# A change to a kernel

A Trainium2 kernel in raw Bass. Each change is traced through the code before it is run; then its result is given, and at the end why.

## The inputs

From the reference program:

~~~python
D_MODEL = 1024
BATCH = 1
SEQ = 2048
DEPTH = 1
M_HEADS = 4
M_DH = D_MODEL // 8
M_W = M_HEADS * M_DH
M_CHUNK = 64
CONV_K = 4
F_HEADS = 8
F_DH = D_MODEL // 16
F_W = F_HEADS * F_DH
Q_BLOCK = 128
D_MIX = M_W + F_W
EPS = 1e-6
SPLITS = (M_W, M_W, M_W, M_W, M_W, M_HEADS, M_HEADS,
          F_W, F_W, F_W, F_W, F_HEADS)
SPLIT_IDX = [int(s) for s in np.cumsum(SPLITS)[:-1]]
D_IN = int(sum(SPLITS))
kernel_name = "hymba_mlstm_fox_adaln_layer"
_drawn_inputs = setup_inputs
def setup_inputs(seed: int = 0) -> dict:
    key = jax.random.key(seed)
    ks = jax.random.split(key, 16)
    f32 = jnp.float32
    x = jax.random.normal(ks[0], (BATCH, SEQ, D_MODEL), f32)
    c = jax.random.normal(ks[1], (BATCH, D_MODEL), f32)
    norm_g = 1.0 + 0.02 * jax.random.normal(ks[2], (DEPTH, D_MODEL), f32)
    w_ada = 0.5 * D_MODEL ** -0.5 * jax.random.normal(ks[3], (DEPTH, D_MODEL, 3 * D_MODEL), f32)
    b_ada = 0.02 * jax.random.normal(ks[4], (DEPTH, 3 * D_MODEL), f32)
    w_in = D_MODEL ** -0.5 * jax.random.normal(ks[5], (DEPTH, D_MODEL, D_IN), f32)
    conv_w = CONV_K ** -0.5 * jax.random.normal(ks[6], (DEPTH, CONV_K, 2 * M_W), f32)
    conv_b = 0.01 * jax.random.normal(ks[7], (DEPTH, 2 * M_W), f32)
    b_igate = 0.1 * jax.random.normal(ks[8], (DEPTH, M_HEADS), f32)
    b_fgate_m = (jnp.linspace(3.0, 6.0, M_HEADS, dtype=f32)[None, :]
                 + 0.1 * jax.random.normal(ks[9], (DEPTH, M_HEADS), f32))
    mlstm_norm_g = 1.0 + 0.02 * jax.random.normal(ks[10], (DEPTH, M_W), f32)
    b_fgate_f = (jnp.linspace(1.0, 5.0, F_HEADS, dtype=f32)[None, :]
                 + 0.1 * jax.random.normal(ks[11], (DEPTH, F_HEADS), f32))
    fox_qnorm_g = 1.0 + 0.02 * jax.random.normal(ks[12], (DEPTH, F_DH), f32)
    fox_knorm_g = 1.0 + 0.02 * jax.random.normal(ks[13], (DEPTH, F_DH), f32)
    w_out = D_MIX ** -0.5 * jax.random.normal(ks[14], (DEPTH, D_MIX, D_MODEL), f32)
    return {"x": x, "c": c, "norm_g": norm_g, "w_ada": w_ada, "b_ada": b_ada,
            "w_in": w_in, "conv_w": conv_w, "conv_b": conv_b, "b_igate": b_igate,
            "b_fgate_m": b_fgate_m, "mlstm_norm_g": mlstm_norm_g, "b_fgate_f": b_fgate_f,
            "fox_qnorm_g": fox_qnorm_g, "fox_knorm_g": fox_knorm_g, "w_out": w_out}
def setup_inputs(seed=0):
    import zlib
    import numpy as np
    out = dict(_drawn_inputs(seed))
    spreads = {}
    factors = {'norm_g': 6.396,
     'b_ada': 2.937,
     'conv_b': 64.0,
     'b_igate': 64.0,
     'mlstm_norm_g': 29.023,
     'fox_qnorm_g': 8.0,
     'fox_knorm_g': 8.0}
    for name, (base, spread) in spreads.items():
        noise = np.random.default_rng([zlib.crc32(name.encode()), seed]).standard_normal(out[name].shape)
        drawn = base * np.exp(spread * noise) if base else spread * noise
        out[name] = __import__('jax').numpy.asarray(drawn.astype(out[name].dtype))
    for name, factor in factors.items():
        out[name] = (out[name] * factor).astype(out[name].dtype)
    return out
~~~

## The kernel

This version passes the check below. Parts that the changes do not touch are left out, as marked.

~~~python
import math
from contextlib import ExitStack
import concourse.bass as bass
from concourse import mybir
F32 = mybir.dt.float32
F32R = mybir.dt.float32r
ALU = mybir.AluOpType
ACT = mybir.ActivationFunctionType
AX_X = mybir.AxisListType.X
P = 128
D_MODEL = 1024
SEQ = 2048
EPS = 1e-6
KT = D_MODEL // P
TT = SEQ // P
NB = 512
TB = SEQ // NB
M_HEADS, M_DH = 4, 128
F_HEADS, F_DH = 8, 64
M_W, F_W = M_HEADS * M_DH, F_HEADS * F_DH
CONV_K = 4
M_GATES = 5 * M_W
F_Q = M_GATES + 2 * M_HEADS
F_GATES = F_Q + 4 * F_W
D_IN = F_GATES + F_HEADS
# ... lines 26 to 29 left out
ADA_ROWS = (CONV_K + 1) * 2 * M_HEADS + 2 + M_HEADS
# ... lines 31 to 33 left out
A_FV, A_MV, A_MO, A_MQ, A_MK, A_MZ, A_FZ = (i * M_HEADS for i in range(7))
COL_G, COL_WS, COL_EM = range(3)
NORM_GAIN = (CONV_K + 1) * 2 * M_HEADS + 2
# ... lines 37 to 40 left out
ROW_I, ROW_F, ROW_FF = 0, 32, 64
ROW_LOW = 16
GATE_ROWS = ROW_FF + ROW_LOW + F_HEADS
def modulate_and_project(nc, block, a, scratch, keep, fox):
    with ExitStack() as ctx:
# ... lines 46 to 48 left out
            return ctx.enter_context(nc.semaphore("a_" + name))
        params, qk_gain = keep["params"], keep["qk_gain"]
        w_land, w_hi, w_lo = keep["w_in_land"], keep["w_in_hi"], keep["w_in_lo"]
        h_hi = sb("h_hi", [P, KT, SEQ], F32R)
        with nc.sbuf_tensor("a_ada_rows", [P, KT, SEQ], F32) as ada_land:
            pass
        h_lo = sb("h_lo", [P, KT, SEQ], F32R)
        ident = keep["ident"]
# ... lines 57 to 68 stand in the diff
            RING = 4
            PIECES = ((0, 2), (2, 4), (4, 6), (6, 7), (7, 8))
            PAIRS_OF_TILES = TT // 2
            ring = [u_copy[:, 0], u_copy[:, 1], work[:, :], stage[:, 1]]
            ON_ACT = 2
            ada_rows = [ada_land[:, k, :] for k in range(KT)]
            ada_sum = stage[:, 0, :]
            x_pairs = [slot.rearrange("p (t d) -> p t d", t=2) for slot in ring]
            G_PAIRS = NB // P // 2
            c_rows = keep["modulated"][0:KT, 0, P:2 * P]
            c_cols = lsb("c_cols", [P, KT])
            one = lsb("one", [P, 1])
            scale = lsb("scale", [P, KT])
            gain = lsb("gain", [P, KT])
            shift = lsb("shift", [P, KT])
            sumsq = lsb("sumsq", [P, TT])
            rms = lsb("rms", [P, TT])
            rstd = lsb("rstd", [P, TT])
            squares = keep["squares"]
            unused = [squares[:, :, :], h_hi[:, KT - 2:, SEQ - NB:]]
            modulated = keep["modulated"]
            gate_sum = modulated[:, :, :].rearrange("p i n -> p (i n)")
            ps_h = [ps_u[:, 1, i, :] for i in range(2)]
# ... lines 92 to 98 stand in the diff
            wg_landed = sem("wg_landed")
            piece_landed = [sem(f"piece_landed{i}") for i in range(3)] + ada_landed
            ada_added = sem("ada_added")
            mod_psum = sem("mod_psum")
            x_scaled_act = sem("x_scaled_act")
            zeroed = sem("zeroed")
            eps_ready = sem("eps_ready")
            ident_ready = sem("ident_ready")
# ... lines 107 to 117 left out
            xt_psum = sem("xt_psum")
            h_hi_ready = sem("h_hi_ready")
            modulated_ready = sem("modulated_ready")
            split_done = sem("split_done")
            gates_psum = sem("gates_psum")
            gates_taken = sem("gates_taken")
# ... lines 124 to 127 left out
            HC = M_HEADS * CHUNKS
            assert F_HEADS * CHUNKS == P and CHUNK == P
# ... lines 130 to 133 left out
            neg_before = lsb("neg_before", [P, 1])
            m_col = lsb("m_col", [HC, 1])
            m_ends = lsb("m_ends", [M_HEADS, 2, CHUNKS])
            f_ends = lsb("f_ends", [F_HEADS, CHUNKS])
            m_next = lsb("m_next", [M_HEADS, CHUNKS + 1])
            f_next = lsb("f_next", [F_HEADS, CHUNKS + 1])
            decay = lsb("decay", [M_HEADS, CHUNKS])
            to_turn = pre_low[0:HC]
            hi_ready = sem("w_hi_ready")
            w_split = sem("w_split")
            wg_split = sem("wg_split")
            u_psum = sem("u_psum")
# ... lines 146 to 171 left out
            G = M_HEADS
            LOADS = ((2, 3 * G - 2, F_Q + 2 * P), (3 * G, 2 * G, 2 * M_W), (5 * G, 2 * G, 0), (7 * G, G, 4 * M_W),
                     (8 * G, G, F_Q + 3 * F_W))
# ... lines 175 to 177 left out
            PARTS = [slice(0, (TB - 1) * NB), slice((TB - 1) * NB, SEQ)]
            fox["after"] = {"u_psum": u_psum, "half_free": half_free, "stored": stored, "w_split": w_split,
# ... lines 180 to 182 left out
            def _(sp):
                ada_view = a["w_ada"][0].rearrange("(k p) n -> p k n", p=P)
                def load_piece(q):
                    first, end = PIECES[q]
                    sp.dma_start(ada_land[:, first:end, :], ada_view[:, first:end, 0:2 * D_MODEL]
                                 ).then_inc(piece_landed[q], 16)
                def load_x(i):
                    sp.dma_start(x_pairs[i % RING], a["x"][0, i * 2 * P:(i + 1) * 2 * P, :].rearrange("(t p) d -> p t d", p=P)
                                 ).then_inc(ring_landed[i % RING], 16)
# ... lines 192 to 211 stand in the diff
                for first, count, column in LOADS:
                    if first == TURN + G:
                        sp.wait_ge(stored, (TURN + 1) * 16)
                        load_ada(0)
                        load_ada(1)
                        for i in range(count):
                            if 2 <= i + 1 < KT:
                                sp.wait_ge(gate_added, i)
                                load_ada(i + 1)
                            sp.wait_ge(w_split, first + i - 1)
                            load_w(i % 2, column + i * P)
                        continue
                    with sp.Fori(0, count // 2) as n:
                        for par in range(2):
                            sp.wait_ge(w_split, n * 2 + par + first - 1)
                            load_w(par, (n * 2 + par) * P + column)
# ... lines 228 to 234 left out
                sp.wait_ge(w_split, END)
                for c in range(2):
                    load_fox_neg_f(sp, scratch, fox, 0, c)
                sp.wait_ge(u_psum, END)
# ... lines 239 to 244 left out
            def _(pool):
# ... lines 246 to 255 left out
                for h in range(HEADS_IN_TILE):
                    part = slice(h * F_DH, (h + 1) * F_DH)
                    pool.dma_start(par_rows[40:41, part], a["fox_qnorm_g"][:, :]).then_inc(param_landed, 16)
                    pool.dma_start(par_rows[41:42, part], a["fox_knorm_g"][:, :]).then_inc(param_landed, 16)
                pool.dma_start(par_rows[42:46, :],
                               a["mlstm_norm_g"].rearrange("b (j p) -> (b j) p", p=P)).then_inc(param_landed, 16)
                for i, row in enumerate((a["b_ada"][0:1, D_MODEL:2 * D_MODEL], a["b_ada"][0:1, 0:D_MODEL], a["norm_g"])):
                    pool.dma_start(par_rows[ADA_ROWS + i * KT:ADA_ROWS + (i + 1) * KT, :],
                                   row.rearrange("b (j p) -> (b j) p", p=P)).then_inc(param_landed, 16)
                for row, heads, name in ((ROW_I, M_HEADS, "b_igate"), (ROW_F, M_HEADS, "b_fgate_m"),
                                         (ROW_FF, F_HEADS, "b_fgate_f")):
                    pool.dma_start(gate_bias[row:row + heads, :], a[name].rearrange("b h -> h b")).then_inc(param_landed, 16)
                pool.affine_select(out=keep["mask"][:, :], in_=keep["mask"][:, :], compare_op=ALU.is_ge, fill=MASKED, base=0,
                                   pattern=[[-1, P]], channel_multiplier=1).then_inc(mask_ready, 1)
                for h in range(HEADS_IN_TILE):
                    part = slice(h * F_DH, (h + 1) * F_DH)
                    pool.wait_ge(ident_ready, h + 1)
                    pool.memset(head_mean[part, part].bitcast(F32), 1.0 / F_DH).then_inc(ident_ready, 1)
                pool.wait_ge(ident_ready, 1 + HEADS_IN_TILE)
                pool.wait_ge(finished, 1 + 2)
                pool.dma_start(scratch["gate_rows"], stage[0:GATE_ROWS, 0, :]).then_inc(stored, 16)
# ... lines 277 to 279 left out
                with pool.Fori(0, (TURN - NORM)) as n:
                    store(scratch["qkT"][:, bass.ds(n * P, P), :].rearrange("s p c -> p s c"), n + NORM, stage[:, :, :])
                def store_array(j):
                    store(scratch["arrays"][(j - TURN) * P:(j - TURN + 1) * P, :], j, stage[:, 0, :])
# ... lines 284 to 294 left out
                for kind, row, heads in ((FF, ROW_FF, F_HEADS), (F, ROW_F, M_HEADS), (I, ROW_I, M_HEADS)):
                    for buf, first in ((pre, row), (pre_low, row + ROW_LOW)):
                        pool.dma_start(buf[0:heads * CHUNKS, kind, :], scratch["gate_rows"][first:first + heads, :].rearrange(
# ... lines 298 to 331 left out
                with pool.Fori(2 * G, END - TURN - 1) as n:
                    store(scratch["arrays"][bass.ds(n * P, P), :], n + TURN, stage[:, 0, :])
                def store_last_tile():
                    for i, cols in enumerate(PARTS):
                        store(scratch["arrays"][(END - TURN - 1) * P:(END - TURN) * P, cols], END - 1 + i, stage[:, 0, cols])
                fox["store_last_tile"] = store_last_tile
            @block.vector
            def _(dve):
                dve.sem_inc(finished, 2)
                def split_w(par, n, j):
                    if n is not None:
                        dve.wait_ge(w_landed[par], n * 16)
                    dve.tensor_copy(w_hi[:, par], w_land[:, par]).then_inc(hi_ready, 1)
                    dve.wait_ge(hi_ready, j + 1)
                    dve.tensor_sub(w_lo[:, par], w_land[:, par], w_hi[:, par].bitcast(F32)).then_inc(w_split, 1)
                dve.memset(keep["eps"][:, :], EPS).then_inc(eps_ready, 1)
                dve.memset(w_gates[:, :, :].bitcast(F32), 0.0).then_inc(wg_split, 1)
# ... lines 349 to 353 left out
                def normalize(i):
                    inverse(i)
                    dve.wait_ge(rstd_ready, i + 1)
                    for t in range(2):
                        dve.tensor_scalar(x_pairs[i % RING][:, t], x_pairs[i % RING][:, t], rstd[:, 2 * i + t:2 * i + t + 1], None,
                                          ALU.mult).then_inc(x_scaled, 1)
                def split_h(b, k):
                    at = b * KT + k
                    cols = slice(b * NB, (b + 1) * NB)
                    dve.wait_ge(modulated_ready, at + 1)
                    dve.tensor_copy(h_hi[:, k, cols], modulated[:, k % 2]).then_inc(h_hi_ready, 1)
                    dve.wait_ge(h_hi_ready, at + 1)
                    dve.tensor_sub(h_lo[:, k, cols], modulated[:, k % 2], h_hi[:, k, cols].bitcast(F32)
                                   ).then_inc(split_done, 1)
# ... lines 368 to 370 left out
                inverse(1)
                dve.wait_ge(c_ready, 1)
                for q, (first, end) in enumerate(PIECES):
                    dve.wait_ge(piece_landed[q], 16)
                    for k in range(first, end):
                        if k == 0:
                            dve.tensor_scalar(ada_sum, ada_rows[k], c_cols[:, k:k + 1], None, ALU.mult).then_inc(ada_added, 1)
                        else:
# ... lines 379 to 394 stand in the diff
                inverse(3)
                dve.wait_ge(mod_psum, 1)
                dve.tensor_add(scale[:, :], ps_mod[:, 0:KT], params[:, ADA_ROWS:ADA_ROWS + KT]).then_inc(scale_ready, 1)
                dve.tensor_add(shift[:, :], ps_mod[:, KT:2 * KT], params[:, ADA_ROWS + KT:ADA_ROWS + 2 * KT]
                               ).then_inc(mod_ready, 1)
                dve.wait_ge(scale_ready, 1)
# ... lines 401 to 409 stand in the diff
                        split_w(1, 1, 1)
                dve.wait_ge(gates_taken, TB)
                dve.sem_inc(half_free, 1)
                dve.sem_inc(u_psum, 1)
                def begin(par, n, j, split=True):
                    dve.wait_ge(u_psum, j + 2)
                    if split:
                        split_w(par, n + 2, j + 2)
                def flat(par):
                    return ps_u[:, par].rearrange("p b n -> p (b n)")
                dve.wait_ge(gain_ready, 1)
                with dve.Fori(0, (TURN - NORM) // 2) as n:
                    for par in range(2):
# ... lines 423 to 425 left out
                        for b in range(TB):
                            cols = slice(b * NB, (b + 1) * NB)
                            dve.wait_ge(means_psum, j * TB + b)
                            dve.tensor_copy(squares[:, 0], work[:, cols]).then_inc(squares_hi, 1)
                            dve.wait_ge(squares_hi, j * TB + b + 1)
                            dve.tensor_sub(squares[:, 1], work[:, cols], squares[:, 0].bitcast(F32)).then_inc(squares_split, 1)
# ... lines 432 to 437 left out
                        dve.tensor_copy(stage[:, 0, :].bitcast(F32R), u_copy[:, par, :]).then_inc(stage_hi, 1)
                        dve.wait_ge(stage_hi, j + 1)
                        dve.tensor_sub(stage[:, 1, :].bitcast(F32R), u_copy[:, par, :],
                                       stage[:, 0, :]).then_inc(finished, 1)
                def turned(par, n, j):
# ... lines 443 to 445 left out
                    dve.tensor_copy(stage[:, 0, :], flat(par)).then_inc(finished, 1)
# ... lines 447 to 449 left out
                    if 0 <= k < KT:
                        dve.wait_ge(ada_landed[k % 2], (k // 2 + 2) * 16)
                        piece = stage[:, 1, k % 2 * D_MODEL:(k % 2 + 1) * D_MODEL]
# ... lines 453 to 476 left out
                def gate_carries():
# ... lines 478 to 480 left out
                    dve.tensor_tensor_scan(out=f_next[:, 1:], data0=ones[0:F_HEADS, 0:CHUNKS], data1=f_ends[:, :],
# ... lines 482 to 512 left out
                for kind, factor in ((0, 1.0), (1, float(M_DH) ** -0.5)):
                    with dve.Fori(0, G // 2) as n:
                        for par in range(2):
# ... lines 516 to 529 left out
                            dve.scalar_tensor_tensor(out=stage[:, 0, :], in0=work[:, :], scalar=factor,
                                                     in1=stage[:, 1, :], op0=ALU.mult, op1=ALU.mult).then_inc(finished, 1)
                def silu(par, n, j, split):
# ... lines 533 to 535 left out
                    dve.tensor_mul(stage[:, 0, :], flat(par), work[:, :]).then_inc(finished, 1)
# ... lines 537 to 542 left out
                def last_silu(i):
                    cols = PARTS[i]
# ... lines 545 to 547 left out
                    dve.tensor_mul(stage[:, 0, cols], flat(1)[:, cols], work[:, cols]).then_inc(finished, 1)
                fox["last_silu"] = last_silu
            @block.tensor
            def _(pe):
                def project(par, j, hi, lo, post=(), blocks=range(TB), between={}):
                    for k in range(KT):
# ... lines 554 to 556 left out
                        for b in blocks:
                            cols = slice(b * NB, (b + 1) * NB)
                            passes += [(b, hi, h_hi, cols), (b, hi, h_lo, cols)]
                        for b in blocks:
                            passes.append((b, lo, h_hi, slice(b * NB, (b + 1) * NB)))
                        for i, (b, w, h, cols) in enumerate(passes):
                            ins = pe.matmul(ps_u[:, par, b, :], w[:, k, :], h[:, k, cols], start=(k == 0 and i < 2 * len(blocks) and h is h_hi),
                                            stop=(k == KT - 1 and w is lo))
                            for first, last, step in post:
                                if first <= k <= last:
                                    slots = (last - first + 1) * len(passes)
                                    at = (k - first) * len(passes) + i
                                    step(1 - par, j - 1, range(at * TT // slots, (at + 1) * TT // slots))
                    ins.then_inc(u_psum, 1)
                def tile(par, j, post=()):
                    pe.wait_ge(w_split, j + 1)
                    pe.wait_ge(half_free, j + 1)
                    project(par, j, w_hi[:, par], w_lo[:, par], post)
                def head_means(par, j, tokens):
                    for t in tokens:
                        b, part = divmod(t, TT // TB)
                        if part < 2:
                            if part == 0:
                                pe.wait_ge(squares_split, j * TB + b + 1)
                            ins = pe.matmul(ps_u[:, par, b, :], head_mean[:, :], squares[:, part], start=(part == 0), stop=(part == 1))
                            if part == 1:
                                ins.then_inc(means_psum, 1)
                def turn(par, source, tokens):
                    view = ps_u[:, par].rearrange("p b (t n) -> p (b t) n", n=P)
# ... lines 586 to 599 left out
                def turn_x(b, k):
                    at = b * KT + k
                    if k == 0:
                        ready = x_scaled_act if b < ON_ACT else x_scaled
                        pe.wait_ge(ready, (b + 1 if b < ON_ACT else b + 1 - ON_ACT) * G_PAIRS * 2)
                    if b:
                        pe.wait_ge(modulated_ready, at - 1)
                    elif k >= len(ps_first):
                        pe.wait_ge(modulated_ready, k - len(ps_first) + 1)
                    for t in range(2 * G_PAIRS):
                        i = b * G_PAIRS + t // 2
# ... lines 611 to 640 stand in the diff
                pe.wait_ge(zeroed, 5)
                pe.wait_ge(ada_added, KT)
                for col in range(2 * KT):
# ... lines 644 to 657 stand in the diff
                    tile(0, n * 2 + 2, ((2, 5, head_means),))
                with pe.Fori(0, (CONV - TURN) // 2) as n:
                    tile(1, n * 2 + 1 + TURN, ((2, 4, turned),))
                    tile(0, n * 2 + 2 + TURN, ((2, 4, turned),))
                with pe.Fori(0, (END - CONV) // 2 - 1) as n:
                    tile(1, n * 2 + 1 + CONV)
                    tile(0, n * 2 + 2 + CONV)
                pe.wait_ge(w_split, END)
                pe.wait_ge(half_free, END)
                def last_tile(between):
                    project(1, END - 1, w_hi[:, 1], w_lo[:, 1], (), range(TB - 1), between)
                    project(1, END - 1, w_hi[:, 1], w_lo[:, 1], (), range(TB - 1, TB))
                fox["last_tile"] = last_tile
            @block.scalar
            def _(act):
                def copy(par, j, func=ACT.Copy):
                    act.wait_ge(u_psum, j + 2)
                    act.wait_ge(finished, j + 2)
                    return act.activation(u_copy[:, par, :], flat(par), func)
                def flat(par):
                    return ps_u[:, par].rearrange("p b n -> p (b n)")
                act.preload_act_table(ACT.Sqrt)
                act.wait_ge(eps_ready, 1)
                def root_mean_square(i):
                    act.wait_ge(ring_landed[i % RING], (i // RING + 1) * 16)
                    for t in range(2):
                        act.activation(unused[t], x_pairs[i % RING][:, t].rearrange("p (s n) -> p s n", s=2), ACT.Square,
                                       accum_out=sumsq[:, 2 * i + t:2 * i + t + 1]).then_inc(sumsq_ready, 1)
                    act.wait_ge(sumsq_ready, 2 * i + 2)
                    act.activation(rms[:, 2 * i:2 * i + 2], sumsq[:, 2 * i:2 * i + 2], ACT.Sqrt, bias=keep["eps"][:, 0:1],
                                   scale=1.0 / D_MODEL).then_inc(rms_ready, 1)
                def modulate(b, k):
                    at = b * KT + k
                    act.wait_ge(xt_psum, at + 1)
                    if at >= 2:
                        act.wait_ge(split_done, at - 1)
                    act.activation(modulated[:, k % 2], turned_x(b, k), ACT.Identity, bias=shift[:, k:k + 1],
# ... lines 695 to 719 stand in the diff
                act.sem_inc(finished, 1)
                act.preload_act_table_set("natural_log_exp_and_others")
                act.wait_ge(half_free, 2)
                act.activation(qk_gain[:, 0:G], params[:, 40:41].broadcast_to([P, G]), ACT.Copy,
                               scale=float(F_DH) ** -0.5)
                act.activation(qk_gain[:, G:2 * G], params[:, 41:42].broadcast_to([P, G]), ACT.Copy).then_inc(gain_ready, 1)
                with act.Fori(0, (TURN - NORM) // 2) as n:
                    for par in range(2):
# ... lines 728 to 731 left out
                        act.wait_ge(means_psum, (j + 1) * TB)
# ... lines 733 to 756 left out
                with act.Fori(0, G) as n:
                    for par in range(2):
# ... lines 759 to 761 left out
                        act.activation(work[:, :], flat(par), ACT.Identity,
# ... lines 763 to 765 left out
                        act.activation(stage[:, 1, :], work[:, :], ACT.Sigmoid).then_inc(sigmoid_ready, 1)
                def sigmoid(par, j, i, cols):
                    act.wait_ge(u_psum, j + 2 + i)
                    act.wait_ge(finished, j + 3)
                    act.activation(work[:, cols], flat(par)[:, cols], ACT.Sigmoid).then_inc(sigmoid_ready, 1)
                with act.Fori(0, (END - SILU) // 2 - 1) as n:
                    for par in range(2):
                        sigmoid(par, n * 2 + par + SILU, 0, slice(0, SEQ))
                sigmoid(0, END - 2, 0, slice(0, SEQ))
# ... lines 775 to 780 left out
def load_fox_k(sp, scratch, fox, pair, c):
    rows = slice(F_W + pair * P, F_W + (pair + 1) * P)
# ... lines 783 to 788 left out
def load_fox_v(sp, scratch, fox, half, pair):
    cols = slice(half * SEQ // 2, (half + 1) * SEQ // 2)
    sp.dma_start(fox["v_tok"][:, :, :, :].rearrange("p t h d -> p (t h d)")[:, cols],
                 scratch["arrays"][(A_FV + pair) * P:(A_FV + pair + 1) * P, cols]).then_inc(fox["v_landed"][half], 16)
def fox_z(fox, pair, J):
    return fox["first_z"] if (pair, J) == (0, 0) else fox["gate_z"][:, J * NB:(J + 1) * NB]
def load_fox_z(sp, scratch, fox, pair, J):
    cols = slice(J * NB, (J + 1) * NB)
    sp.dma_start(fox_z(fox, pair, J), scratch["arrays"][(A_FZ + pair) * P:(A_FZ + pair + 1) * P, cols]
                 ).then_inc(fox["z_landed"][J == TB - 1], 16)
def forgetting_heads(nc, block, a, scratch, keep, fox, w_land):
    with ExitStack() as ctx:
# ... lines 801 to 806 left out
        QT = NB // P
        GROUPS = TT // QT
        HP = HEADS_IN_TILE
        PAIRS = F_HEADS // HP
# ... lines 811 to 817 left out
        IN_W = W_LAND // BLOCK2
        REST = (HP * QT - IN_W) * BLOCK2
        after = fox["after"]
        probs_tail = keep["u_copy"]
        tail = probs_tail[:, :, :].rearrange("p h t -> p (h t)")
        FIRST_HEAD = P * QT * (QT + 1) // 2
# ... lines 824 to 826 left out
        stage_1 = keep["stage"][:, 1]
        probs_t = [sb("probs_t", [P, HP, NB])[:, :, :], heads(keep["work"][:, HP * NB:2 * HP * NB])]
        inv_wide = stage_1[:, 3 * NB:4 * NB].rearrange("p (r h d) -> p r h d", r=QT, h=HP)
        y_out = keep["stage"][:, 0, 0:2 * NB].rearrange("p (i c) -> p i c", i=2)
# ... lines 831 to 859 left out
        def probs(n, J, h, r, cols):
            if J == 3 and r == 0:
                return probs_tail[:, h, cols]
            if (n, J) == (0, 0):
                first = h * FIRST_HEAD + P * r * (r + 1) // 2
                return tail[:, first + cols.start:first + cols.stop]
            region = (n + (J == 2)) % 2
            width = (J + 1) * NB
            row = {0: h * QT + r, 1: h * QT + r, 2: h * QT + r, 3: (r - 2) * HP + h if r > 1 else h}[J]
            in_rest = J == 0 or (J == 2 and row >= IN_W) or (J == 3 and r == 1)
            first = (row - IN_W if J == 2 and in_rest else row) * width
            return (rests if in_rest else mains)[region][:, first + cols.start:first + cols.stop]
# ... lines 872 to 876 left out
        CHUNKS_OF = [(n, J, r, c, NB if c < J else (r + 1) * P, c == J)
                     for n in range(PAIRS) for J in range(GROUPS) for r in range(QT) for c in range(J + 1)]
        PER_PAIR = len(STEPS) // PAIRS
        LAST_CHUNK = [m for m, chunk in enumerate(CHUNKS_OF) if chunk[-1]]
# ... lines 881 to 885 left out
        USE_OF = {use: u for u, use in enumerate(USES)}
# ... lines 887 to 902 left out
        for n in range(1, PAIRS):
            at = (n - 1) * PER_PAIR
            POINTS += [(at + 24, n * PER_PAIR), (at + 36, n * PER_PAIR + 12), (at + 38, n * PER_PAIR + 12),
                       (at + 58.5, (n + 1) * PER_PAIR)]
        def produced(s):
            if s >= POINTS[-1][0]:
                return POINTS[-1][1]
            (s0, c0), (s1, c1) = next(pair for pair in zip(POINTS, POINTS[1:]) if pair[0][0] <= s < pair[1][0])
# ... lines 911 to 913 left out
        ROWS = [(m, (n, J, r, h, c * NB + width)) for m, (n, J, r, c, width, last) in enumerate(CHUNKS_OF) if last
                for h in range(HP)]
        first_rows = HP * QT
        EXPS, at = [], first_rows
        for s in range(len(STEPS)):
            following = STEPS[s + 1][:2] if s + 1 < len(STEPS) and STEPS[s + 1][2] == 0 else None
            here = []
            while at < len(ROWS):
                m, row = ROWS[at]
                ready = m < produced(s - 1) and len(here) < 2 and sum(x[-1] for x in here) + row[-1] <= WIDEST
                if not (ready or (following is not None and row[:2] == following)):
                    break
                here.append(row)
                at += 1
            EXPS.append(here)
        assert at == len(ROWS) and produced(-1) == QT
# ... lines 930 to 932 left out
        def _(sp):
            first_loads, load_late, load_carry, load_again, memory_rest = memory["sync"](sp)
            sp.wait_ge(after["u_psum"], U_TILES + 2)
# ... lines 936 to 997 left out
        def _(pool):
            pool.wait_ge(fox["mask_ready"], 1)
            for n in range(PAIRS):
                for J in range(GROUPS):
                    pool.wait_ge(landed[J], (n + 1) * FOX_LANDED)
                    for r in range(QT):
                        at = group_index(n, J) * QT + r
                        if (n, J, r) == (0, 1, QT - 1):
                            fox["store_last_tile"]()
                        if at >= QT:
                            pool.wait_ge(s_used, HP * (LAST_CHUNK[at - QT] + 1))
# ... lines 1009 to 1019 left out
        def _(pe):
            def scores(m):
                n, J, r, c, width, last = CHUNKS_OF[m]
# ... lines 1023 to 1026 left out
                rows = slice(r * P, (r + 1) * P)
                banks = [ps_s[:, m % SLOTS, h, :] for h in range(HP)]
                for q, k in ((HI, HI), (LO, HI), (HI, LO)):
                    for h in range(HP):
                        own = slice(h * F_DH, (h + 1) * F_DH)
# ... lines 1032 to 1035 left out
            def turn(n, J, kt):
                for h in range(HP):
# ... lines 1038 to 1041 left out
                    for r in range(columns_of(J, kt) // P, QT):
                        ins = pe.transpose(ps_t[:, u % T_BANKS, r * P:(r + 1) * P],
                                           probs(n, J, h, r, slice(kt * P, (kt + 1) * P)), ident[:, :])
# ... lines 1045 to 1053 left out
            def product(s, n, J, kt):
# ... lines 1055 to 1063 left out
                first = columns_of(J, kt)
                for h in range(HP):
                    ins = pe.matmul(ps_o[h * F_DH:(h + 1) * F_DH, first:], v_tok[:, kt, h, :],
                                    probs_t[s % 2][:, h, first:], start=(kt == 0), stop=(kt == key_tiles(J) - 1))
# ... lines 1068 to 1077 left out
            for s, step in enumerate(STEPS):
# ... lines 1079 to 1091 left out
        def _(dve):
            def logits(m):
                n, J, r, c, width, last = CHUNKS_OF[m]
                keys = slice(c * NB, c * NB + width)
                bias = diagonal(n, J, r) if last else neg_f[c]
                if last:
# ... lines 1098 to 1105 left out
                if last:
# ... lines 1107 to 1110 left out
            def copies(s):
                n, J, kt = STEPS[s]
                for h in range(HP):
                    u = USE_OF["probs", n, J, kt, h]
                    if on_vector(USES[u]):
                        first = columns_of(J, kt)
# ... lines 1117 to 1119 left out
                        dve.tensor_copy(probs_t[s % 2][:, h, first:], ps_t[:, u % T_BANKS, first:]
# ... lines 1121 to 1127 left out
            def gate(n, J):
# ... lines 1129 to 1132 left out
                else:
                    dve.wait_ge(z_landed[J == TB - 1], (n + 1) * (16 if J == TB - 1 else 3 * 16))
# ... lines 1135 to 1150 left out
            for s, (n, J, kt) in enumerate(STEPS):
# ... lines 1152 to 1165 left out
        def _(act):
            act.preload_act_table_set("natural_log_exp_and_others")
            memory_early, memory_rest = memory["scalar"](act)
            def exponential(n, J, r, h, width):
                act.wait_ge(max_ready, rows_before(n, J) + r * HP + h + 1)
                row = probs(n, J, h, r, slice(0, width))
                act.activation(row, row, ACT.Exp, bias=neg_max[:, J, h, r:r + 1],
                               accum_out=row_sum[:, J, r, h:h + 1]).then_inc(exp_ready, 1)
            def copies(s):
                n, J, kt = STEPS[s]
                for h in range(HP):
                    u = USE_OF["probs", n, J, kt, h]
                    if not on_vector(USES[u]):
                        first = columns_of(J, kt)
# ... lines 1180 to 1182 left out
                        act.activation(probs_t[s % 2][:, h, first:], ps_t[:, u % T_BANKS, first:], ACT.Copy
                                       ).then_inc(copied_by_act, 1)
            for m in range(produced(-1)):
                n, J, r, c, width, last = CHUNKS_OF[m]
                if last:
# ... lines 1188 to 1194 left out
            for s in range(len(STEPS)):
                due = s + 1 < len(STEPS) and STEPS[s + 1][2] == 0
                if due:
                    for row in EXPS[s]:
                        exponential(*row)
                if s + 1 < len(STEPS):
                    copies(s + 1)
                if not due:
                    for row in EXPS[s]:
                        exponential(*row)
# ... lines 1205 to 1207 left out
def memory_buffers(nc):
    H, W = M_HEADS, M_DH + 1
    with ExitStack() as ctx:
# ... lines 1211 to 1214 left out
        mem = {"w_hi": sb("w_hi", [P, KT, D_MODEL], F32R),
# ... lines 1216 to 1234 left out
        mem["w_lo"] = sb("w_lo", [P, KT, D_MODEL], F32R)
# ... lines 1236 to 1243 left out
def memory_heads_and_output(nc, ctx, a, scratch, keep, w_land, out, mem):
    def sem(name):
        return ctx.enter_context(nc.semaphore("m_" + name))
    H, W = M_HEADS, M_DH + 1
# ... lines 1248 to 1250 left out
    (w_hi, w_lo, y, ones, future, decay, m_prev, o_in, gate, v_in, state, scores, to_turn, den, stats, moments, rstd, result,
     gated, normed, z_in, g_max, w_in, diff, q_w, k_w, x_in, update) = (mem[name] for name in (
         "w_hi", "w_lo", "y", "ones", "future", "decay", "m_prev", "o_in", "gate", "v_in", "state", "scores", "to_turn", "den",
# ... lines 1254 to 1258 left out
    def at(i):
        return slice(i * W, (i + 1) * W)
    numerators = ps_m[:, 0:2, 0:2 * W].rearrange("p b (h w) -> p b h w", w=W)
    num = [ps_m[:, h // 2, at(h % 2)] for h in range(H)]
    new = [ps_m[:, 0, at(2)], ps_m[:, 1, at(2)], ps_m[:, 2, at(0)], ps_m[:, 2, at(1)]]
# ... lines 1264 to 1313 left out
    def sync_parts(sp):
        def tile_rows(first, c):
            return scratch["arrays"][first * P:(first + H) * P, bass.ds(c * CHUNK, CHUNK)].rearrange("(h p) t -> p h t", p=P)
# ... lines 1317 to 1326 left out
        def load_x(par, c):
            sp.dma_start(x_in[:, par, :], a["x"][0, bass.ds(c * CHUNK, CHUNK), :]).then_inc(x_landed[par], 16)
# ... lines 1329 to 1352 left out
        def main(fox_stored):
            load_late(1, 1)
            for par in range(2):
                load_x(par, par)
            for y_stored, count in fox_stored:
                sp.wait_ge(y_stored, count)
            reload_late(0, 2)
            with sp.Fori(0, CHUNKS // 2 - 2) as n:
                for par in range(2):
                    reload(1 - par, n * 2 + par + 3)
                    store(par, n * 2 + par)
                    load_x(par, n * 2 + par + 2)
# ... lines 1365 to 1369 left out
            for b in range(ON):
                cols = slice(b * NB, (b + 1) * NB)
                sp.wait_ge(last_added, b + 1)
                sp.dma_start(out[0, SEQ - CHUNK:, cols], result[:, 1, cols]).then_inc(last_stored, 16)
# ... lines 1374 to 1402 left out
    def tensor_parts(pe):
# ... lines 1404 to 1428 left out
        def products(par, c):
# ... lines 1430 to 1496 left out
    def vector_parts(dve):
        def low_weights(ks):
            for k in ks:
                dve.wait_ge(w_hi_ready, k + 1)
                dve.tensor_sub(w_lo[:, k, :], w_land[:, k, :], w_hi[:, k, :].bitcast(F32)).then_inc(w_ready, 1)
# ... lines 1502 to 1620 left out
        def main():
# ... lines 1622 to 1633 left out
            for b in range(ON):
                cols = slice(b * NB, (b + 1) * NB)
                dve.wait_ge(projected, CHUNKS + b)
                dve.tensor_mul(update[:, 1, cols], ps_out[:, b, :], gate[:, cols]).then_inc(out_taken, 1)
                dve.wait_ge(out_taken, 1 + CHUNKS + b)
                dve.tensor_add(result[:, 1, cols], update[:, 1, cols], x_in[:, 1, cols]).then_inc(last_added, 1)
        return early, main
    def scalar_parts(act):
        def high_weights(ks):
            for k in ks:
                act.activation(w_hi[:, k, :], w_land[:, k, :], ACT.Copy).then_inc(w_hi_ready, 1)
# ... lines 1645 to 1674 left out
        def main(w_landed, fox_stored):
            act.wait_ge(w_landed, 16)
            high_weights(range(6))
            for y_stored, count in fox_stored:
                act.wait_ge(y_stored, count)
# ... lines 1680 to 1694 left out
def layer(nc, a, out):
# ... lines 1696 to 1713 left out
    with ExitStack() as ctx:
        keep = {
            "params": ctx.enter_context(nc.sbuf_tensor("params", [P, PARAM_ROWS], F32)),
            "gate_cols": ctx.enter_context(nc.sbuf_tensor("gate_cols", [P, 3, M_HEADS, CHUNKS], F32)),
            "eps": ctx.enter_context(nc.sbuf_tensor("eps", [P, 1], F32)),
            "qk_gain": ctx.enter_context(nc.sbuf_tensor("qk_gain", [P, 2 * M_HEADS], F32)),
        }
        for name in ("param_landed", "stored"):
            keep[name] = ctx.enter_context(nc.semaphore(name))
        keep["w_in_land"] = ctx.enter_context(nc.sbuf_tensor("w_in_land", [P, 2, KT, P], F32))
        for name in ("w_in_hi", "w_in_lo"):
            keep[name] = ctx.enter_context(nc.sbuf_tensor(name, [P, 2, KT, P], F32R))
        fox = {"landed": [ctx.enter_context(nc.semaphore(f"fox_landed{i}")) for i in range(TB)]}
        keep["ident"] = ctx.enter_context(nc.sbuf_tensor("ident", [P, P], F32))
        mem = memory_buffers(nc)
        with ExitStack() as outer:
# ... lines 1730 to 1738 left out
            keep["modulated"] = osb("modulated", [P, 2, NB])
# ... lines 1740 to 1748 left out
            w_land = outer.enter_context(nc.sbuf_tensor("w_land", [P, KT, D_MODEL], F32))
# ... lines 1750 to 1772 left out
~~~

## The check

Each version is built for the chip and then run in the instruction-level simulator with its race detector on. The run must end, and the outputs must be finite and agree with the reference within bounds. A version can fail by a data race, a semaphore race, a deadlock, NaN or inf, wrong values, a read of memory that it has not written, or a refusal by the build. The simulator fills memory that was never written with NaN and refuses most reads of bytes that still belong to an earlier tile.

## Change 1, to the kernel above

~~~diff
--- before.py
+++ after.py
@@ -57,12 +57,12 @@
         head_mean = sb("head_mean", [P, P], F32R)
         par_rows = keep["modulated"][0:PARAM_ROWS, 0, 0:P]
         gate_bias = sb("gate_bias", [GATE_ROWS, 1])
-        wg_land = keep["modulated"][:, 1, 0:KT * (2 * M_HEADS + F_HEADS)].rearrange("p (k n) -> p k n", k=KT)
         w_view = a["w_in"][0].rearrange("(k p) n -> p k n", p=P)
         param_landed = keep["param_landed"]
         with ExitStack() as late:
             def lsb(name, shape, dt=F32):
                 return late.enter_context(nc.sbuf_tensor("a1_" + name, shape, dt))
+            wg_land = lsb("wg_land", [P, KT, 2 * M_HEADS + F_HEADS])
             w_gates = lsb("w_gates", [P, KT, GATE_ROWS], F32R)
             u_copy, work, stage = keep["u_copy"], keep["work"], keep["stage"]
             ps_u = late.enter_context(nc.psum_tensor("a1_ps_u", [P, 2, TB, NB], F32))
@@ -92,7 +92,8 @@
             ps_first = ps_h + [ps_u[:, 0, b, :] for b in range(1, TB)]
             def turned_x(b, k):
                 return ps_h[k % 2] if b else ps_first[k % len(ps_first)]
-            ps_mod, ps_gates = ps_u[:, 1, 2, :], ps_u[:, 1, 3, :]
+            ps_mod = ps_u[:, 1, 2, :]
+            ps_gates = [ps_u[:, 1, 3 - i, :] for i in range(2)]
             c_landed = sem("c_landed")
             ring_landed = [sem(f"ring_landed{i}") for i in range(RING)]
             ada_landed = [sem(f"ada_landed{i}") for i in range(2)]
@@ -192,20 +193,19 @@
                 def load_w(par, column):
                     sp.dma_start(w_land[:, par], w_view[:, :, bass.ds(column, P)]).then_inc(w_landed[par], 16)
                 sp.dma_start(c_rows[:, :], a["c"].rearrange("b (k p) -> (b k) p", p=P)).then_inc(c_landed, 16)
-                for i in range(PAIRS_OF_TILES):
-                    if i >= RING:
-                        sp.wait_ge(xt_psum, ((i - RING) // G_PAIRS + 1) * KT)
+                load_x(0)
+                load_x(1)
+                for q in range(len(PIECES)):
+                    load_piece(q)
+                load_x(2)
+                load_w(0, F_Q)
+                load_x(3)
+                sp.dma_start(wg_land[:, :, 0:2 * M_HEADS], w_view[:, :, M_GATES:F_Q]).then_inc(wg_landed, 16)
+                sp.dma_start(wg_land[:, :, 2 * M_HEADS:], w_view[:, :, F_GATES:D_IN]).then_inc(wg_landed, 16)
+                load_w(1, F_Q + P)
+                for i in range(RING, PAIRS_OF_TILES):
+                    sp.wait_ge(xt_psum, ((i - RING) // G_PAIRS + 1) * KT)
                     load_x(i)
-                    if i == 1:
-                        load_piece(0)
-                        load_piece(1)
-                        sp.dma_start(wg_land[:, :, 0:2 * M_HEADS], w_view[:, :, M_GATES:F_Q]).then_inc(wg_landed, 16)
-                        sp.dma_start(wg_land[:, :, 2 * M_HEADS:], w_view[:, :, F_GATES:D_IN]).then_inc(wg_landed, 16)
-                        load_w(0, F_Q)
-                        for q in range(2, len(PIECES)):
-                            load_piece(q)
-                    if i == 3:
-                        load_w(1, F_Q + P)
                 def load_ada(k):
                     sp.dma_start(stage[:, 1, k % 2 * D_MODEL:(k % 2 + 1) * D_MODEL],
                                  a["w_ada"][0, k * P:(k + 1) * P, 2 * D_MODEL:]).then_inc(ada_landed[k % 2], 16)
@@ -379,16 +379,6 @@
                             dve.wait_ge(ada_added, k)
                             dve.scalar_tensor_tensor(out=ada_sum, in0=ada_rows[k], scalar=c_cols[:, k:k + 1], in1=ada_sum,
                                                      op0=ALU.mult, op1=ALU.add).then_inc(ada_added, 1)
-                dve.wait_ge(wg_split, 1)
-                dve.wait_ge(wg_landed, 2 * 16)
-                for n, (row, first, count) in enumerate(((ROW_I, 0, M_HEADS), (ROW_F, M_HEADS, M_HEADS),
-                                                         (ROW_FF, 2 * M_HEADS, F_HEADS))):
-                    part = wg_land[:, :, first:first + count]
-                    hi = w_gates[:, :, row:row + count]
-                    dve.tensor_copy(hi, part).then_inc(wg_split, 1)
-                    dve.wait_ge(wg_split, 2 + 2 * n)
-                    dve.tensor_sub(w_gates[:, :, row + ROW_LOW:row + ROW_LOW + count], part, hi.bitcast(F32)
-                                   ).then_inc(wg_split, 1)
                 split_w(0, 1, 0)
                 dve.wait_ge(half_free, 1)
                 inverse(2)
@@ -401,9 +391,22 @@
                 dve.scalar_tensor_tensor(out=gain[:, :], in0=scale[:, :], scalar=1.0,
                                          in1=params[:, ADA_ROWS + 2 * KT:ADA_ROWS + 3 * KT],
                                          op0=ALU.add, op1=ALU.mult).then_inc(mod_ready, 1)
+                def split_gates():
+                    dve.wait_ge(wg_split, 1)
+                    dve.wait_ge(wg_landed, 2 * 16)
+                    for n, (row, first, count) in enumerate(((ROW_I, 0, M_HEADS), (ROW_F, M_HEADS, M_HEADS),
+                                                             (ROW_FF, 2 * M_HEADS, F_HEADS))):
+                        part = wg_land[:, :, first:first + count]
+                        hi = w_gates[:, :, row:row + count]
+                        dve.tensor_copy(hi, part).then_inc(wg_split, 1)
+                        dve.wait_ge(wg_split, 2 + 2 * n)
+                        dve.tensor_sub(w_gates[:, :, row + ROW_LOW:row + ROW_LOW + count], part, hi.bitcast(F32)
+                                       ).then_inc(wg_split, 1)
                 for b in range(TB):
                     for k in range(KT):
                         split_h(b, k)
+                        if (b, k) == (0, 0):
+                            split_gates()
                         if 0 < b < TB - 1 and k in (2, 5):
                             normalize((b + 1) * G_PAIRS + (k == 5))
                     if b == 1:
@@ -611,30 +614,30 @@
                         ins = pe.transpose(turned_x(b, k)[:, t * P:(t + 1) * P], x_pairs[i % RING][:, t % 2, k * P:(k + 1) * P],
                                            ident[:, :])
                     ins.then_inc(xt_psum, 1)
-                def first_products(b):
+                def first_products(at):
+                    b, k = divmod(at, KT)
                     cols = slice(b * NB, (b + 1) * NB)
-                    pe.wait_ge(split_done, (b + 1) * KT)
-                    pe.wait_ge(w_split, 1)
-                    for k in range(KT):
-                        for w, h in ((w_hi, h_hi), (w_hi, h_lo), (w_lo, h_hi)):
-                            last = k == KT - 1 and w is w_lo
-                            ins = pe.matmul(ps_u[:, 0, b, :], w[:, 0, k, :], h[:, k, cols],
-                                            start=(k == 0 and w is w_hi and h is h_hi), stop=last)
-                            if last and b == TB - 1:
-                                ins.then_inc(u_psum, 1)
-                            yield
-                    if b:
-                        pe.wait_ge(gates_taken, b)
-                    else:
+                    pe.wait_ge(split_done, at + 1)
+                    if at == 0:
+                        pe.wait_ge(w_split, 1)
+                    for w, h in ((w_hi, h_hi), (w_hi, h_lo), (w_lo, h_hi)):
+                        ins = pe.matmul(ps_u[:, 0, b, :], w[:, 0, k, :], h[:, k, cols],
+                                        start=(k == 0 and w is w_hi and h is h_hi), stop=(k == KT - 1 and w is w_lo))
+                    if at == TB * KT - 1:
+                        ins.then_inc(u_psum, 1)
+                def gate_products(at):
+                    b, k = divmod(at, KT)
+                    cols = slice(b * NB, (b + 1) * NB)
+                    if at == 0:
                         pe.wait_ge(wg_split, 7)
-                    for k in range(KT):
-                        for h in (h_hi, h_lo):
-                            ins = pe.matmul(ps_gates[0:GATE_ROWS], w_gates[:, k, :], h[:, k, cols],
-                                            start=(k == 0 and h is h_hi), stop=(k == KT - 1 and h is h_lo))
-                            if k == KT - 1 and h is h_lo:
-                                ins.then_inc(gates_psum, 1)
-                            yield
-                PER_TURN = 5 * KT // KT
+                    if k == 0 and b > 1:
+                        pe.wait_ge(gates_taken, b - 1)
+                    for i, h in enumerate((h_hi, h_lo)):
+                        ins = pe.matmul(ps_gates[b % 2][0:GATE_ROWS], w_gates[:, k, :], h[:, k, cols],
+                                        start=(k == 0 and i == 0), stop=(k == KT - 1 and i == 1))
+                    if k == KT - 1:
+                        ins.then_inc(gates_psum, 1)
+                LAG = 4
                 ahead = len(ps_first)
                 for k in range(ahead):
                     turn_x(0, k)
@@ -644,14 +647,14 @@
                     first = (D_MODEL + col * P) % (2 * D_MODEL)
                     ins = pe.matmul(ps_mod[:, col:col + 1], ada_sum[:, first:first + P], one[:, :], start=True, stop=True)
                 ins.then_inc(mod_psum, 1)
-                for b in range(TB + 1):
-                    products = first_products(b - 1) if b else iter(())
-                    for k in range(KT):
-                        if b < TB and (b or k >= ahead):
-                            turn_x(b, k)
-                        for _ in range(PER_TURN):
-                            next(products, None)
-                    next(products, None)
+                done = 0
+                for at in range(ahead, TB * KT + LAG):
+                    if at < TB * KT:
+                        turn_x(*divmod(at, KT))
+                    while done <= at - LAG:
+                        first_products(done)
+                        gate_products(done)
+                        done += 1
                 pe.wait_ge(ident_ready, 1 + HEADS_IN_TILE)
                 with pe.Fori(0, (TURN - NORM) // 2) as n:
                     tile(1, n * 2 + 1, ((2, 5, head_means),))
@@ -695,25 +698,28 @@
                                    scale=gain[:, k:k + 1]).then_inc(modulated_ready, 1)
                 def take_gates(b):
                     act.wait_ge(gates_psum, b + 1)
-                    act.activation(stage[0:GATE_ROWS, 0, b * NB:(b + 1) * NB], ps_gates[0:GATE_ROWS], ACT.Identity,
+                    act.activation(stage[0:GATE_ROWS, 0, b * NB:(b + 1) * NB], ps_gates[b % 2][0:GATE_ROWS], ACT.Identity,
                                    bias=gate_bias[:, 0:1]).then_inc(gates_taken, 1)
-                def scale_x(i):
+                def scale_x(i, parts=range(2)):
                     act.wait_ge(rstd_ready, i + 1)
-                    for t in range(2):
+                    for t in parts:
                         x = x_pairs[i % RING][:, t]
                         act.activation(x, x, ACT.Copy, scale=rstd[:, 2 * i + t:2 * i + t + 1]).then_inc(x_scaled_act, 1)
                 for i in range(ON_ACT * G_PAIRS):
                     root_mean_square(i)
-                    if i % 2:
-                        scale_x(i - 1)
-                        scale_x(i)
+                    if i == 1:
+                        scale_x(0)
+                        scale_x(1)
+                scale_x(2)
                 act.wait_ge(mod_ready, 2)
                 for b in range(TB):
                     for k in range(KT):
                         modulate(b, k)
+                        if b == 0 and k in (1, 3):
+                            scale_x(3, [k // 2])
                         if 0 < b < TB - 1 and k in (1, 4):
                             root_mean_square((b + 1) * G_PAIRS + (k == 4))
-                        if b and k == 7:
+                        if b and k == 5:
                             take_gates(b - 1)
                 take_gates(TB - 1)
                 act.wait_ge(gates_taken, TB)
~~~

### Trace

1. Diff, in order.
- `wg_land` leaves `modulated[:, 1]` for its own `[P, 8, 16]` F32 tensor, 512 B per partition.
- `ps_gates` becomes two banks: `ps_u[:,1,3]` (even b) and `ps_u[:,1,2]` (odd b). The latter is also `ps_mod`.
- Sync queue: x pairs, pieces, `w_land` and `wg_land` loads are reordered. The ring wait stays for i>=4.
- Vector: the gate split moves from before `split_w(0, 1, 0)` to after `split_h(0,0)`.
- PE: the generator is replaced by `first_products(at)`, `gate_products(at)` and `LAG = 4`, touching `split_done`, `w_split`, `wg_split`, `gates_taken`, `gates_psum` and `u_psum`.
- Scalar: `scale_x` takes `parts`; pair 3 is scaled inside the b=0 loop; `take_gates` moves from k==7 to k==5.

2. `wg_land`: who writes before the read? Two DMAs fill columns 0:8 and 8:16, each incrementing `wg_landed` by 16. `dve.wait_ge(wg_landed, 2 * 16)` needs both in full, so sharing one semaphore does not allow an early pass. Columns read are 0:4, 4:8 and 8:16, all written. `modulate(0,1)` now overwrites `modulated[:,1]` while the split may be pending, and no weight lives there any more.

3. Does 512 B fit? Printed sizes: `h_hi` and `h_lo` 131072; `w_in_*` 24576; `u_copy`, `work` and `stage` 40960 if shaped as indexed; `modulated` 4096, `squares` 4096. That is 204800 of about 212992. Printed small ones (ident, head_mean, mask, gate_cols, params, w_gates 2816, columns, carries) add roughly 6200 B. About 2000 B are left before the unprinted `pre`, `ones` and others, which may be views. The full total cannot be formed from the printed lines; this remains a risk, not a finding.

4. Sync order: can a load block another? Before i=4 nothing waits. Then i=4,5 wait `xt_psum` >= 8 and i=6,7 wait 16. Slot 0 held pair 0 of block 0, whose eight turns are done at 8; slot 2 held pair 2 of block 1, done at 16. All pieces, `w_land` and `wg_land` loads precede these waits, so nothing that PE needs for turns 0 to 7 sits behind them.

5. Gate split counts. The memset gives `wg_split` 1. n=0: copy 2, wait 2, subtract 3; n=1: 4, wait 4, 5; n=2: 6, wait 6, 7. PE waits 7, which is the total. Removed from its old place are waits on `wg_split` 1 and `wg_landed` 32; both travel with the block, and nothing between old and new place reads `w_gates`.

6. Start of the pipeline. `ps_first` has 5 entries, so turns 0..4 go ahead. ACT must first reach `x_scaled_act` 4: `scale_x(0)` and `scale_x(1)` at i==1 give 4. Then `scale_x(2)` waits `rstd_ready` 3, from `inverse(2)`, which precedes `mod_psum` on Vector. Its `half_free` wait is incremented in left-out lines and keeps its position relative to `split_w`. Does `inverse(2)` depend on `scale_x(2)`? Its input is the rms of pair 2, which ACT computes before `scale_x(2)`. No cycle is visible.

7. First PE trips. at=5: `turn_x(0,5)` waits `modulated_ready` 1; then products 0 and 1 wait `split_done` 1 and 2. ACT: `modulate(0,0)`, `modulate(0,1)`, half of pair 3, `modulate(0,2)` (waits `split_done` 1), `modulate(0,3)` (2), other half. These need `xt_psum` 4, already reached. Vector runs `split_h(0,0)`, the gate split (DMA only), then `split_h(0,1)`. At at=8 PE waits `x_scaled_act` 8: 4+2+1+1 = 8, obtained after `modulate(0,3)`. Pair 3 uses columns `2*i+t` = 6 and 7, and `rstd_ready` 4 comes from `inverse(3)`, before the mod adds. It closes.

8. PSUM half 0. Block 0 turns use banks (0,1), (0,2), (0,3) for k=2,3,4 and (0,1) again at k=7. Products 0..7 write (0,0). Product 8 writes (0,1) after `split_done` 9, which follows `modulate(0,7)` and therefore its read. Banks (0,2) and (0,3) are taken later still. ps_h: turn 8 reuses bank (1,0) last used by k=5 and waits `modulated_ready` 7; turn 9 waits 8 and covers k=6. Both readers are done.

9. Does gate block 1 collide with `ps_mod` in (1,2)? The scale add is waited for through `scale_ready`, and ACT's `act.wait_ge(mod_ready, 2)` covers the shift add. `modulate` follows, then splits; PE writes (1,2) only after `split_done` 9. Both Vector reads are complete through that chain. The `start=True` there clears bits only for a finished region.

10. Gate double buffer. Block 2 starts with `gates_taken` 1, block 3 with 2: each waits for the read of its own bank. `take_gates(0)` stands at ACT (1,5), after `modulate` 13, and needs gate product 7, which PE issues after turn 11; so turn 13 lies beyond it without depending on `take_gates(0)`. Could PE stall earlier? Gate product 16 comes at at=20, and reaching it needs only turns to 20, while `take_gates(0)` precedes `modulate` 14. Turn 15 waits `modulated_ready` 14, so ACT must pass `take_gates(0)` first; product 7 was issued before that. Likewise `take_gates(2)` at (3,5) needs product 23, issued at at=27, before turn 29. No cycle.

11. Middle blocks. Turn 16 needs `x_scaled` 4: `normalize(4)` and `normalize(5)` run after `split_h(1,2)` and `split_h(1,5)`, needing rms(4) and rms(5) at ACT (1,1) and (1,4). Their loads wait `xt_psum` 8. Block 3: loads 6 and 7 wait 16, and rms at (2,1) and (2,4) comes after it. Counts agree.

12. Accumulation. Each block's first hi×hi matmul has `start`; the rest add in the same bank. Interleaved groups lie in different banks, and the Trainium skill's page on PSUM confines the clear to one 2 KiB bank. Gate output has 88 rows by 512 columns, one bank.

13. Last trip. at=35 gives done=31; `u_psum` is incremented by the last `w_lo` matmul at 31, followed by gate product 31 and `gates_psum` 4. `take_gates(3)` brings `gates_taken` to 4; only then does Vector raise `half_free` and `u_psum`. The next tile writes half 1 after `half_free` 2, so both gate banks are drained. `take_gates` writes `stage[:,0]`, where `ada_sum` was read before `mod_psum`; that read is closed.

14. Weighing: no unordered access, cycle or count mismatch appears. The riskiest new access is the odd gate bank shared with `ps_mod`, closed by `pe.wait_ge(split_done, at + 1)` behind `mod_ready` 2. What remains is the unformable space total for 512 B. The forecast is a pass.

Verdict before the run: it passes the check (chance of passing: 83 in 100).

### Result

The version passed the check. It also gave the right result on a Trainium2 chip.

## Why change 1 passed

A near version failed with a data race:

~~~text
RaceCondition: Single-core race (core 0)
WRITE(modulated) without proper synchronization with prior op WRITE(modulated) that updates a_wg_landed to 16, but this WRITE only waited on a_wg_landed >= 0. The prior op is SDMA packets on HWDGE queue of SP (qSPDynamicHW) engines 0,1,2,3,4,5,6,7,8,9,10,11,12,13,14,15 (#11 on engine 0).
Prior Instruction I-63 :  SP DMACopy out=[dt.float32@modulated_set+512:[[1024, 128], [16, 8], [1, 8]]] in=[dt.float32@in_w_in_set+2560:[[4624, 128], [591872, 8], [1, 8]]] queue=qSPDynamicHW mode=Copy oob_is_err=True cce_op=AluOpType.bypass single_packet=False ant_dge_precooked=True  update:S[a_wg_landed]+=16
[cut]
~~~

From that version to this one:

~~~diff
--- before.py
+++ after.py
@@ -58,5 +58,4 @@
         par_rows = keep["modulated"][0:PARAM_ROWS, 0, 0:P]
         gate_bias = sb("gate_bias", [GATE_ROWS, 1])
-        wg_land = keep["modulated"][:, 1, 0:KT * (2 * M_HEADS + F_HEADS)].rearrange("p (k n) -> p k n", k=KT)
         w_view = a["w_in"][0].rearrange("(k p) n -> p k n", p=P)
         param_landed = keep["param_landed"]
@@ -64,4 +63,5 @@
             def lsb(name, shape, dt=F32):
                 return late.enter_context(nc.sbuf_tensor("a1_" + name, shape, dt))
+            wg_land = lsb("wg_land", [P, KT, 2 * M_HEADS + F_HEADS])
             w_gates = lsb("w_gates", [P, KT, GATE_ROWS], F32R)
             u_copy, work, stage = keep["u_copy"], keep["work"], keep["stage"]
~~~

The easiest place to break is the gate weights' landing buffer. The change moves `split_gates()`, and with it `dve.wait_ge(wg_landed, 2 * 16)`, to after `split_h(0, 0)`.

In the kernel before, `wg_land` was a view of `modulated[:, 1]`. What protected it was that Vector waited for `wg_landed` 32 before the additions that raise `mod_ready`, and Scalar runs `act.wait_ge(mod_ready, 2)` before `modulate`. After the move that chain no longer contains the landing: `modulate(0, 1)` waits for `xt_psum` 2 and, as `at >= 2` is false, for no `split_done`.

`wg_land = lsb("wg_land", [P, KT, 2 * M_HEADS + F_HEADS])` makes this harmless by giving the weights their own bytes. The near version kept the view. Its message names the DMA from `w_in` column 2560, which is `M_GATES`, into `modulated+512`, which is slot 1, and a later WRITE that waited only for `a_wg_landed >= 0`. That WRITE is likely the activation of `modulate(0, 1)`; the cut message does not name it.

The deciding rule, from the message: a write over DMA-written bytes must be ordered after that DMA's completion. The Trainium skill's DMA page likewise makes the full increment the sign that data has landed.

The trace in hindsight. Step 2 decided it: it saw that `modulate(0,1)` overwrites `modulated[:,1]` while the split may be pending, and that no weight lives there now.

Step 10 is false in "Turn 15 waits `modulated_ready` 14, so ACT must pass `take_gates(0)` first". Value 14 is reached by `modulate` 13, which runs before `take_gates(0)`. The first turn that needs it passed is 16, which waits for 15; product 7 comes after turn 11, so the absence of a cycle stands.

Step 3 left the space total open because allocations are not printed; the build settles that it fits. Step 6 rested on an unprinted `half_free` increment, and the run shows that it arrives.

To carry over. When a wait on a DMA moves later on one engine, list every buffer that the old position protected through later semaphores, including views shared with another engine's output. Then check that each such buffer has another ordering or bytes of its own.
